# A change to a kernel

A Trainium2 kernel in Tile. Each change is traced through the code before it is run; then its result is given, and at the end why.

## The inputs

From the reference program:

~~~python
D_MODEL = 1024
BATCH = 1
SEQ = 512
DEPTH = 2
CHUNK = 64
N_MIXERS = 2
N_GDN = (DEPTH + 1) // 2
N_HGRN = DEPTH // 2
EPS = 1e-6
GDN_HEADS = 8
GDN_HEAD_DIM = D_MODEL // GDN_HEADS
GDN_KEY_WIDTH = GDN_HEADS * GDN_HEAD_DIM
GDN_VAL_WIDTH = GDN_HEADS * GDN_HEAD_DIM
GDN_CONV_WIDTH = 2 * GDN_KEY_WIDTH + GDN_VAL_WIDTH
GDN_IN_WIDTH = GDN_CONV_WIDTH + GDN_VAL_WIDTH + 2 * GDN_HEADS
CONV_K = 4
HGRN_FORGET_DIM = 128
HGRN_HEADS = D_MODEL // HGRN_FORGET_DIM
HGRN_VALUE_DIM = D_MODEL // HGRN_HEADS
HGRN_WIDTH = HGRN_HEADS * HGRN_FORGET_DIM
HGRN_IN_WIDTH = 4 * HGRN_WIDTH
SUB = 16
N_SUB = CHUNK // SUB
MLP_HIDDEN = 4 * D_MODEL
kernel_name = "hybrid_gdn_hgrn2_stream_encoder"
_drawn_inputs = setup_inputs
def setup_inputs(seed: int = 0) -> dict:
    key = jax.random.key(seed)
    ks = jax.random.split(key, 17)
    f32 = jnp.float32
    nrm = lambda kk, shape: jax.random.normal(kk, shape, f32)
    x = nrm(ks[0], (BATCH, SEQ, D_MODEL))
    gdn_w_in = nrm(ks[1], (N_GDN, D_MODEL, GDN_IN_WIDTH)) * D_MODEL ** -0.5
    gdn_conv = nrm(ks[2], (N_GDN, CONV_K, GDN_CONV_WIDTH)) * CONV_K ** -0.5
    gdn_a_log = jnp.log(jax.random.uniform(ks[3], (N_GDN, GDN_HEADS), f32, 1.0, 16.0))
    dt = jnp.exp(jax.random.uniform(ks[4], (N_GDN, GDN_HEADS), f32, math.log(1e-3), math.log(1e-1)))
    gdn_dt_bias = dt + jnp.log(-jnp.expm1(-dt))
    gdn_onorm = 1.0 + 0.02 * nrm(ks[5], (N_GDN, GDN_HEAD_DIM))
    gdn_w_out = nrm(ks[6], (N_GDN, GDN_VAL_WIDTH, D_MODEL)) * GDN_VAL_WIDTH ** -0.5
    hgrn_w_in = nrm(ks[7], (N_HGRN, D_MODEL, HGRN_IN_WIDTH)) * D_MODEL ** -0.5
    hgrn_lb_logits = 0.1 * nrm(ks[8], (DEPTH, HGRN_WIDTH))
    hgrn_gnorm = 1.0 + 0.02 * nrm(ks[9], (N_HGRN, HGRN_WIDTH))
    hgrn_w_out = nrm(ks[10], (N_HGRN, HGRN_WIDTH, D_MODEL)) * HGRN_WIDTH ** -0.5
    norm_mix = 1.0 + 0.02 * nrm(ks[11], (DEPTH, D_MODEL))
    norm_mlp = 1.0 + 0.02 * nrm(ks[12], (DEPTH, D_MODEL))
    mlp_w_up = nrm(ks[13], (DEPTH, D_MODEL, MLP_HIDDEN)) * D_MODEL ** -0.5
    mlp_w_down = nrm(ks[14], (DEPTH, MLP_HIDDEN, D_MODEL)) * MLP_HIDDEN ** -0.5
    norm_final = 1.0 + 0.02 * nrm(ks[15], (D_MODEL,))
    return {"x": x, "gdn_w_in": gdn_w_in, "gdn_conv": gdn_conv, "gdn_a_log": gdn_a_log,
            "gdn_dt_bias": gdn_dt_bias, "gdn_onorm": gdn_onorm, "gdn_w_out": gdn_w_out,
            "hgrn_w_in": hgrn_w_in, "hgrn_lb_logits": hgrn_lb_logits, "hgrn_gnorm": hgrn_gnorm,
            "hgrn_w_out": hgrn_w_out, "norm_mix": norm_mix, "norm_mlp": norm_mlp,
            "mlp_w_up": mlp_w_up, "mlp_w_down": mlp_w_down, "norm_final": norm_final}
def setup_inputs(seed=0):
    import zlib
    import numpy as np
    out = dict(_drawn_inputs(seed))
    spreads = {}
    factors = {'gdn_onorm': 3.995,
     'hgrn_lb_logits': 8.0,
     'hgrn_gnorm': 24.632,
     'norm_final': 8.168,
     'norm_mlp': 4.097}
    for name, (base, spread) in spreads.items():
        noise = np.random.default_rng([zlib.crc32(name.encode()), seed]).standard_normal(out[name].shape)
        drawn = base * np.exp(spread * noise) if base else spread * noise
        out[name] = __import__('jax').numpy.asarray(drawn.astype(out[name].dtype))
    for name, factor in factors.items():
        out[name] = (out[name] * factor).astype(out[name].dtype)
    return out
~~~

## The kernel

This version passes the check below.

~~~python
import math
from contextlib import ExitStack
from itertools import chain
import numpy as np
import concourse.bacc as bacc
import concourse.bass as bass
import concourse.tile as tile
from concourse import mybir
from concourse.bass_utils import run_bass_kernel_spmd
F32 = mybir.dt.float32
F32R = mybir.dt.float32r
U8 = mybir.dt.uint8
AF = mybir.ActivationFunctionType
ALU = mybir.AluOpType
PSUM = bass.MemoryType.PSUM
T, D, HID, NH, P = 512, 1024, 4096, 8, 128
NB = D // P
B = 32
MIX = {"ma": 2, "mb": 3}
NC = T // P
EPS = 1e-6
WARM = 2
LEVELS = (1, 2, 4, 8, 16)
HLEVELS = (2, 4, 8, 16, 32)
GATES = ((), (), (), (), (0,), (), (1,), (), (2,), (3,))
class Net:
    def __init__(self, tc, ctx, a):
        self.tc, self.nc, self.a = tc, tc.nc, a
        pool = lambda name, bufs=1, **kw: ctx.enter_context(tc.tile_pool(name=name, bufs=bufs, **kw))
        self.cp = pool("const")
        self.hp = pool("resid")
        self.wp = pool("weights")
        self.sp = pool("work")
        self.pj = pool("proj_psum", 3, space=PSUM)
        self.mx = pool("mix_psum", 1, space=PSUM)
        self.n = 0
        self.last_switch, self.since_switch = None, []
    def name(self, s):
        self.n += 1
        return f"{s}_{self.n}"
    def const(self, key, shape, dt=F32):
        t = self.cp.tile(shape, dt, tag=key, name=key)
        self.nc.sync.dma_start(out=t, in_=self.a[key])
        return t
    def mask(self, key, shape):
        m = self.cp.tile(shape, U8, tag=key, name=key)
        t = self.work("gate", shape, bufs=2)
        self.nc.sync.dma_start(out=t, in_=self.a[key])
        self.nc.gpsimd.tensor_copy(out=m, in_=t)
        return m
    def work(self, tag, shape=None, dt=F32, bufs=1):
        return self.sp.tile(shape or [P, T], dt, tag=tag, bufs=bufs, name=self.name(tag))
    def mix(self, name, shape=None, tag="ma"):
        return self.mx.tile(shape or [P, T], F32, tag=tag, bufs=MIX[tag], name=self.name(name))
    def acc(self, shape=None):
        return self.pj.tile(shape or [P, T], F32, tag="pj", name=self.name("pj"))
    def after(self, i, prev):
        self.tc.add_manual_dep(
            i.ins, prev.ins.name,
            mybir.DependencyInfo(mybir.DependencyClass.NoSync, mybir.DependencyReason.DATA),
            reason="table order")
    def act(self, out, in_, func, **kw):
        i = self.nc.scalar.activation(out=out, in_=in_, func=func, **kw)
        self.after(i, self.last_switch)
        self.since_switch.append(i)
        return i
    def table(self, name):
        i = self.nc.scalar.preload_act_table_set(name)
        for p in self.since_switch or ([self.last_switch] if self.last_switch else []):
            self.after(i, p)
        self.last_switch, self.since_switch = i, []
    def weight_tiles(self):
        tile = lambda tag, dt, bufs: self.wp.tile([P, NB, 256], dt, tag=tag, bufs=bufs, name=self.name(tag))
        return tile("raw", F32, 2), tile("whi", F32R, 3), tile("wlo", F32R, 3)
    def weights(self, src, hi_eng=("s", "s"), lo_eng=("g", "v")):
        raw, hi, lo = self.weight_tiles()
        self.nc.sync.dma_start(out=raw, in_=src)
        for i in (0, 1):
            self.split_weights(raw, hi, lo, slice(4 * i, 4 * i + 4), hi_eng[i], lo_eng[i])
        return hi, lo
    def split_weights(self, raw, hi, lo, k, hi_eng, lo_eng):
        nc = self.nc
        if hi_eng == "s":
            nc.scalar.copy(out=hi[:, k], in_=raw[:, k])
        else:
            nc.vector.tensor_copy(out=hi[:, k], in_=raw[:, k])
        e = nc.gpsimd if lo_eng == "g" else nc.vector
        e.tensor_tensor(out=lo[:, k], in0=raw[:, k], in1=hi[:, k].bitcast(F32), op=ALU.subtract)
    def project(self, blocks, y, tokens=slice(0, T)):
        n, mm = tokens.stop - tokens.start, self.nc.tensor.matmul
        out = [self.acc([P, n]) if i < 3 else self.mix("pj", [P, n], tag="mb") for i in range(len(blocks))]
        for k in range(NB):
            yh, yl = (t[:, tokens] for t in y[k])
            for o, ((hi, lo), b) in zip(out, blocks):
                c = slice(b * P, (b + 1) * P)
                mm(o, lhsT=hi[:, k, c], rhs=yh, start=(k == 0), stop=False)
                mm(o, lhsT=hi[:, k, c], rhs=yl, start=False, stop=False)
                mm(o, lhsT=lo[:, k, c], rhs=yh, start=False, stop=(k == NB - 1))
        return out
    def stream(self, src, y, first=None, wide=0, tokens=slice(0, T)):
        n = src.shape[0]
        if wide:
            first = first or [self.weights(src[i]) for i in range(wide)]
            yield from self.project([(w, b) for w in first for b in (0, 1)], y, tokens)
        for i in range(wide, n):
            w = self.weights(src[i])
            for b in (0, 1):
                yield self.project([(w, b)], y, tokens)[0]
    def rsqrt(self, x, tag, n=NC):
        nc = self.nc
        y = self.work(tag + "y", [P, n])
        t = self.work(tag + "t", [P, n])
        r = self.work(tag + "r", [P, n], bufs=2)
        self.act(y, x, AF.Ln)
        self.act(y, y, AF.Exp, scale=-0.5)
        nc.vector.tensor_tensor(out=t, in0=y, in1=y, op=ALU.mult)
        nc.vector.tensor_tensor(out=t, in0=t, in1=x, op=ALU.mult)
        nc.vector.tensor_scalar(out=t, in0=t, scalar1=-0.5, scalar2=1.5, op0=ALU.mult, op1=ALU.add)
        nc.vector.tensor_tensor(out=r, in0=y, in1=t, op=ALU.mult)
        return r
    def square_into(self, first, src, eng="g"):
        nc = self.nc
        if first:
            self.sq = self.work("sqacc")
            nc.gpsimd.tensor_tensor(out=self.sq, in0=src, in1=src, op=ALU.mult)
        else:
            t = self.work("z", bufs=3)
            nc.scalar.activation(out=t, in_=src, func=AF.Square)
            e = nc.gpsimd if eng == "g" else nc.vector
            e.tensor_tensor(out=self.sq, in0=self.sq, in1=t, op=ALU.add)
    def rstd(self, square=False, add=EPS):
        nc = self.nc
        ps = self.mix("ps")
        for c in range(NC):
            nc.tensor.matmul(ps[:, c:c + 1], lhsT=self.sq[:, c * P:(c + 1) * P], rhs=self.ones[:, 0:1],
                             start=True, stop=True)
        x = self.work("rsx", [P, NC])
        nc.vector.tensor_scalar(out=x, in0=ps[:, 0:NC], scalar1=1.0 / D, scalar2=add,
                                op0=ALU.mult, op1=ALU.add)
        if square:
            r = self.work("rsq", [P, NC], bufs=2)
            nc.vector.reciprocal(out=r, in_=x)
        else:
            r = self.rsqrt(x, "rs")
        pb = self.mix("pb")
        for c in range(NC):
            nc.tensor.matmul(pb[:, c * P:(c + 1) * P], lhsT=r[:, c:c + 1].to_broadcast([P, P]),
                             rhs=self.ident, start=True, stop=True)
        rb = self.work("rB", bufs=2)
        nc.scalar.copy(out=rb, in_=pb)
        return r, rb
    def split_norm(self, c, wcol):
        nc = self.nc
        yh = self.hp.tile([P, T], F32R, tag=f"yh{c}", name=self.name("yh"))
        yl = self.hp.tile([P, T], F32R, tag=f"yl{c}", name=self.name("yl"))
        nc.vector.tensor_scalar(out=yh, in0=self.h[c], scalar1=wcol, scalar2=None, op0=ALU.mult)
        nc.vector.scalar_tensor_tensor(out=yl, in0=self.h[c], scalar=wcol, in1=yh.bitcast(F32),
                                       op0=ALU.mult, op1=ALU.subtract)
        return yh, yl
    def renew(self, c, norm, sq_eng="g"):
        with self.tc.high_priority(offset=3000 if c == NB - 1 else 0):
            self.y[c] = self.split_norm(c, self.nw[:, norm * NB + c:norm * NB + c + 1])
            self.square_into(c == 0, self.h[c], sq_eng)
    def setup(self, w):
        nc = self.nc
        self.table("natural_log_exp_and_others")
        self.h, self.y = [], [None] * NB
        zeros = self.work("gate", bufs=2)
        nc.vector.memset(zeros, 0.0)
        warm = self.mix("warm")
        for _ in range(WARM):
            nc.tensor.matmul(warm, lhsT=zeros[:, 0:P], rhs=zeros, start=True, stop=True)
        pairs = [self.weight_tiles() for _ in (0, 1)]
        start = 0
        for end in (1, 2, 4, 6, 8):
            k = slice(start, end)
            for c in range(start, end):
                self.h.append(self.load_x(c))
                if c == 0:
                    self.nw = self.const("norms", [P, 5 * NB])
            for i, (raw, hi, lo) in enumerate(pairs):
                nc.sync.dma_start(out=raw[:, k], in_=w[i][:, k])
                self.split_weights(raw, hi, lo, k, "s", "gv"[i])
            start = end
        self.ident = self.const("ident", [P, P])
        self.ones = self.const("ones", [P, P])
        self.tri = self.const("tri", [P, P])
        self.lmask = self.mask("lmask", [P, len(LEVELS), B])
        self.dmask = self.const("dmask", [P, B])
        self.ident32 = self.const("ident32", [P, B])
        return [(hi, lo) for _, hi, lo in pairs]
    def load_x(self, c):
        tag, bufs = (("kd", 3), ("aa", 3), ("n", 2))[c % 3]
        t = self.work(tag, bufs=bufs)
        self.nc.sync.dma_start(out=t, in_=self.a["x"][:, c])
        return t
    def gdn(self, first):
        nc, a = self.nc, self.a
        self.emask = self.const("emask", [P, P])
        self.conv = self.const("conv", [P, 3 * NH, 4])
        self.onorm = self.const("onorm", [P, 1])
        self.pick = self.const("pick", [4 * NH, 2 * NH])
        alog = self.cp.tile([P, NH], F32, tag="alog", name="alog")
        nc.sync.dma_start(out=alog, in_=a["alog"].partition_broadcast(P))
        dtb = self.cp.tile([P, NH], F32, tag="dtb", name="dtb")
        nc.sync.dma_start(out=dtb, in_=a["dtb"].partition_broadcast(P))
        abraw = self.work("gate", [P, NB, 2 * NH], bufs=2)
        nc.sync.dma_start(out=abraw, in_=a["gdn_ab"])
        ab = self.work("x", [P, NB, 4 * NH], F32R)
        hi = ab[:, :, 0:2 * NH]
        nc.scalar.copy(out=hi, in_=abraw)
        nc.vector.tensor_tensor(out=ab[:, :, 2 * NH:], in0=abraw, in1=hi.bitcast(F32), op=ALU.subtract)
        for c in range(NB):
            self.renew(c, 0, "g" if c % 2 else "v")
        blocks = self.stream(a["gdn_in"][0:3 * NH // 2], self.y, first, 2)
        blocks = chain([next(blocks) for _ in range(4)], blocks)
        with self.tc.high_priority(offset=3000):
            _, self.rb = self.rstd()
            self.gdn_decay(ab, alog, dtb)
        self.o, self.on = [None] * NH, [None] * NH
        hd = {0: self.gdn_conv(0, blocks)}
        self.gdn_silu([hd[0]])
        for j in range(NH + 2):
            todo = []
            if j + 1 < NH:
                hd[j + 1] = self.gdn_conv(j + 1, blocks)
                todo.append(hd[j + 1])
            sg = []
            for i in GATES[j]:
                sg += self.gdn_gates(i)
            with self.tc.high_priority(offset=3000):
                if j >= 2:
                    self.gdn_scan(j - 2, hd)
                if j < NH:
                    self.gdn_local(j, hd)
                if 1 <= j <= NH:
                    self.gdn_inverse(j - 1, hd)
                if todo or sg:
                    self.gdn_silu(todo, sg)
            for h, t in sg:
                self.gdn_gated(h, t)
        self.h = [self.load_x(c) for c in range(NB)]
    def gdn_decay(self, ab, alog, dtb):
        nc = self.nc
        pab = self.mix("pab", [4 * NH, T], tag="mb")
        for k in range(NB):
            for i, y in enumerate(self.y[k]):
                nc.tensor.matmul(pab, lhsT=ab[:, k], rhs=y, start=(k == 0 and i == 0), stop=(k == NB - 1 and i == 1))
        zab = self.work("z", [4 * NH, T], bufs=3)
        nc.vector.tensor_tensor(out=zab, in0=pab, in1=self.rb[0:4 * NH], op=ALU.mult)
        pt = self.mix("pt", [P, NC, 2 * NH])
        for c in range(NC):
            nc.tensor.matmul(pt[:, c], lhsT=zab[:, c * P:(c + 1) * P], rhs=self.pick, start=True, stop=True)
        sm = lambda n: self.cp.tile([P, NC, NH], F32, tag="ab_" + n, name="ab_" + n)
        at, u, g, beta = sm("a"), sm("u"), sm("g"), sm("beta")
        row = lambda t: t.unsqueeze(1).to_broadcast([P, NC, NH])
        nc.vector.tensor_tensor(out=at, in0=pt[:, :, 0:NH], in1=row(dtb), op=ALU.add)
        nc.vector.scalar_tensor_tensor(out=u, in0=at, scalar=-1.0, in1=at, op0=ALU.mult, op1=ALU.max)
        self.act(u, u, AF.Exp, scale=-1.0)
        self.act(u, u, AF.Ln, bias=1.0)
        nc.vector.scalar_tensor_tensor(out=u, in0=at, scalar=0.0, in1=u, op0=ALU.max, op1=ALU.add)
        self.act(alog, alog, AF.Exp)
        nc.vector.scalar_tensor_tensor(out=g, in0=u, scalar=-1.0, in1=row(alog), op0=ALU.mult, op1=ALU.mult)
        self.act(beta, pt[:, :, NH:2 * NH], AF.Exp, scale=-1.0)
        nc.vector.tensor_scalar(out=beta, in0=beta, scalar1=1.0, scalar2=None, op0=ALU.add)
        nc.vector.reciprocal(out=beta, in_=beta)
        pg = self.mix("pg", [P, 2, NC * NH])
        g2 = g.rearrange("p c h -> p (c h)")
        nc.tensor.matmul(pg[:, 0], lhsT=self.tri, rhs=g2, start=True, stop=True)
        nc.tensor.matmul(pg[:, 1], lhsT=self.ones, rhs=g2, start=True, stop=True)
        gc, gl, neg, egl, ekl = sm("gc"), sm("gl"), sm("neg"), sm("egl"), sm("ekl")
        flat = lambda t: t.rearrange("p c h -> p (c h)")
        nc.vector.tensor_copy(out=flat(gc), in_=pg[:, 0])
        nc.vector.tensor_copy(out=flat(gl), in_=pg[:, 1])
        self.act(neg, gc, AF.Exp)
        nc.vector.tensor_scalar(out=neg, in0=neg, scalar1=-1.0, scalar2=None, op0=ALU.mult)
        self.act(egl, gl, AF.Exp)
        nc.vector.tensor_tensor(out=ekl, in0=gl, in1=gc, op=ALU.subtract)
        self.act(ekl, ekl, AF.Exp)
        prow = self.mix("prow", [NH, T])
        for c in range(NC):
            nc.tensor.transpose(prow[:, c * P:(c + 1) * P], gc[:, c], self.ident)
        self.rows = self.work("rB", [NH, T], F32R, bufs=2), self.work("sqacc", [NH, T], F32R)
        nc.scalar.copy(out=self.rows[0], in_=prow)
        nc.vector.tensor_tensor(out=self.rows[1], in0=prow, in1=self.rows[0].bitcast(F32), op=ALU.subtract)
        self.ident8 = self.cp.tile([NH, NH], F32R, tag="ident8", name="ident8")
        nc.scalar.copy(out=self.ident8, in_=self.ident[0:NH, 0:NH])
        self.cols = dict(gc=gc, neg=neg, egl=egl, ekl=ekl, beta=beta)
    def gdn_conv(self, j, blocks):
        nc = self.nc
        kq = self.work("kq", [P, 2, T], bufs=4)
        v = self.work("v", bufs=4)
        for i, dst in enumerate((kq[:, 1], kq[:, 0], v)):
            z = self.work("z", bufs=3)
            nc.vector.tensor_tensor(out=z, in0=next(blocks), in1=self.rb, op=ALU.mult)
            w = self.conv[:, i * NH + j]
            nc.scalar.activation(out=dst, in_=z, func=AF.Copy, scale=w[:, 3:4])
            for s in (1, 2, 3):
                nc.vector.scalar_tensor_tensor(out=dst[:, s:], in0=z[:, :T - s], scalar=w[:, 3 - s:4 - s],
                                               in1=dst[:, s:], op0=ALU.mult, op1=ALU.add)
        return kq, v
    def gdn_silu(self, heads, gates=()):
        self.table("silu_and_others")
        for kq, v in heads:
            self.act(kq, kq, AF.Silu)
            self.act(v, v, AF.Silu)
        for _, g in gates:
            self.act(g, g, AF.Silu)
        self.table("natural_log_exp_and_others")
    def gdn_gates(self, i):
        w = self.weights(self.a["gdn_in"][3 * NH // 2 + i])
        out = []
        for b in (0, 1):
            p = self.project([(w, b)], self.y)[0]
            g = self.work("gate", bufs=2)
            self.nc.vector.tensor_tensor(out=g, in0=p, in1=self.rb, op=ALU.mult)
            out.append((2 * i + b, g))
        return out
    def gdn_gated(self, h, g):
        self.nc.vector.tensor_tensor(out=g, in0=g, in1=self.on[h], op=ALU.mult)
        self.o[h] = self.split(g, *(self.work(n, dt=F32R, bufs=NH) for n in ("oh", "ol")))
    def col(self, n, c, h):
        return self.cols[n][:, c, h:h + 1]
    def gdn_local(self, h, hd):
        nc, mm, ident = self.nc, self.nc.tensor.matmul, self.ident
        kq, v = hd[h]
        k, q = kq[:, 0], kq[:, 1]
        ck = lambda t, c: t[:, c * P:(c + 1) * P]
        col = lambda n, c: self.col(n, c, h)
        ssk, ssq = self.work("ssk", [P, NC]), self.work("ssq", [P, NC], bufs=3)
        kd, e = self.work("kd", bufs=3), self.work("e")
        pk = self.mix("pk")
        for c in range(NC):
            nc.tensor.transpose(ck(pk, c), ck(k, c), ident)
        for c in range(NC):
            nc.scalar.activation(out=ck(kd, c), in_=ck(pk, c), func=AF.Square, accum_out=ssk[:, c:c + 1])
        for c in range(NC):
            nc.vector.tensor_scalar(out=ck(kd, c), in0=ck(pk, c), scalar1=col("ekl", c), scalar2=None, op0=ALU.mult)
        pq = self.mix("pq")
        for c in range(NC):
            nc.tensor.transpose(ck(pq, c), ck(q, c), ident)
        for c in range(NC):
            nc.scalar.activation(out=ck(e, c), in_=ck(pq, c), func=AF.Square, accum_out=ssq[:, c:c + 1])
        xk, irk, nd = (self.work(n, [P, NC]) for n in ("xk", "irk", "nd"))
        dd = self.work("dd", [P, NC], bufs=3)
        nc.vector.tensor_scalar(out=xk, in0=ssk, scalar1=EPS, scalar2=None, op0=ALU.add)
        rk = self.rsqrt(xk, "rk")
        nc.vector.tensor_tensor(out=irk, in0=xk, in1=rk, op=ALU.mult)
        nc.vector.reciprocal(out=dd, in_=xk)
        nc.vector.tensor_tensor(out=dd, in0=dd, in1=self.cols["beta"][:, :, h], op=ALU.mult)
        nc.vector.tensor_scalar(out=nd, in0=dd, scalar1=-1.0, scalar2=None, op0=ALU.mult)
        pv = self.mix("pv")
        for c in range(NC):
            nc.tensor.transpose(ck(pv, c), ck(v, c), ident)
        for c in range(NC):
            nc.scalar.activation(out=ck(v, c), in_=ck(pv, c), func=AF.Copy, scale=irk[:, c:c + 1])
        pe = self.mix("pe")
        for i, row in enumerate(self.rows):
            mm(pe, lhsT=self.ident8[:, h:h + 1].to_broadcast([NH, P]), rhs=row, start=(i == 0), stop=(i == 1))
        eg = self.work("x")
        for c in range(NC):
            nc.vector.scalar_tensor_tensor(out=ck(e, c), in0=ck(pe, c), scalar=col("gc", c), in1=self.emask,
                                           op0=ALU.subtract, op1=ALU.add)
        self.act(eg, pe, AF.Exp)
        self.act(e, e, AF.Exp)
        n, aa = self.work("n", bufs=2), self.work("aa", bufs=3)
        for c2 in range(0, NC, 2):
            pga = self.mix("pga", [P, 2, 2, P])
            for c in (c2, c2 + 1):
                mm(pga[:, c - c2], lhsT=ck(k, c), rhs=kq[:, :, c * P:(c + 1) * P], start=True, stop=True)
            for c in (c2, c2 + 1):
                nc.vector.scalar_tensor_tensor(out=ck(n, c), in0=pga[:, c - c2, 0], scalar=nd[:, c:c + 1],
                                               in1=ck(e, c), op0=ALU.mult, op1=ALU.mult)
            nc.vector.tensor_tensor(out=aa[:, c2 * P:(c2 + 2) * P].rearrange("p (c t) -> p c t", c=2),
                                    in0=pga[:, :, 1],
                                    in1=e[:, c2 * P:(c2 + 2) * P].rearrange("p (c t) -> p c t", c=2), op=ALU.mult)
        nc.gpsimd.tensor_tensor(out=q, in0=eg, in1=q, op=ALU.mult)
        hd[h] = (kq, kd, v, q, aa, n, ssq, dd)
    def gdn_inverse(self, h, hd):
        nc, mm, ident = self.nc, self.nc.tensor.matmul, self.ident
        n = hd[h][5].rearrange("p (c t) -> p c t", c=NC)
        blk = [slice(b, b + B) for b in range(0, P, B)]
        small = lambda name, bufs=1: self.work(name, [P, NC, B], bufs=bufs)
        psum = lambda name: self.mix(name, [P, NC, B], tag="mb")
        flat = lambda t: t.rearrange("p c t -> p (c t)")
        mask = lambda i: self.lmask[:, i].unsqueeze(1).to_broadcast([P, NC, B])
        uw = self.work("uw", [P, 2, T], bufs=2)
        u = uw[:, 0].rearrange("p (c t) -> p c t", c=NC)
        nc.gpsimd.memset(uw[:, 0], 0.0)
        ud, wd = small("ud"), small("wd")
        nc.gpsimd.tensor_copy(out=wd, in_=self.ident32.unsqueeze(1).to_broadcast([P, NC, B]))
        nt = small("xd")
        for b in blk:
            nc.vector.transpose(out=nt[b], in_=n[b, :, b])
        nc.vector.copy_predicated(out=wd, mask=mask(0), data=nt)
        nc.vector.transpose(out=flat(ud), in_=flat(wd))
        for i in range(1, len(LEVELS)):
            px = psum("px")
            for c in range(NC):
                for b in blk:
                    mm(px[b, c], lhsT=n[b, c, b], rhs=wd[b, c], start=True, stop=True,
                       tile_position=(b.start, b.start))
            x = small("xd")
            nc.scalar.copy(out=x, in_=px)
            pu = psum("pu")
            for c in range(NC):
                for b in blk:
                    mm(pu[b, c], lhsT=x[b, c], rhs=ud[b, c], start=True, stop=True,
                       tile_position=(b.start, b.start))
            nc.vector.copy_predicated(out=ud, mask=mask(i), data=pu)
            nc.vector.transpose(out=flat(wd), in_=flat(ud))
        for b in blk:
            nc.gpsimd.tensor_copy(out=u[b, :, b], in_=ud[b])
        px, x = psum("px"), small("xd")
        for c in range(NC):
            for l, r in (blk[0:2], blk[2:4]):
                mm(px[r, c], lhsT=n[l, c, r], rhs=wd[l, c], start=True, stop=True, tile_position=(l.start, r.start))
        for r in (blk[1], blk[3]):
            nc.scalar.copy(out=x[r], in_=px[r])
        pu = psum("pu")
        l, r = blk[0], blk[1]
        w2 = self.work("w2", [P, NC, 2 * B])
        for c in range(NC):
            for l, r in (blk[0:2], blk[2:4]):
                mm(pu[l, c], lhsT=x[r, c], rhs=ud[r, c], start=True, stop=True, tile_position=(r.start, l.start))
            mm(pu[blk[1], c], lhsT=ud[blk[1], c], rhs=x[blk[1], c], start=True, stop=True, tile_position=(B, B))
        for l, r in (blk[0:2], blk[2:4]):
            nc.vector.tensor_copy(out=u[l, :, r], in_=pu[l])
        nc.gpsimd.memset(w2[0:B, :, B:2 * B], 0.0)
        for i in (0, 1):
            nc.gpsimd.tensor_copy(out=w2[blk[i], :, i * B:(i + 1) * B], in_=wd[blk[i]])
        nc.vector.tensor_copy(out=w2[blk[1], :, 0:B], in_=pu[blk[1]])
        l, r = slice(0, 64), slice(64, P)
        px = self.mix("px", [P, NC, 2 * B], tag="mb")
        for c in range(NC):
            mm(px[r, c], lhsT=n[l, c, r], rhs=w2[l, c], start=True, stop=True, tile_position=(0, 64))
        nc.scalar.copy(out=w2[r], in_=px[r])
        pu = self.mix("pu", [P, NC, 2 * B], tag="mb")
        for c in range(NC):
            mm(pu[l, c], lhsT=w2[r, c], rhs=u[r, c, r], start=True, stop=True, tile_position=(64, 0))
        nc.vector.tensor_copy(out=u[l, :, r], in_=pu[l])
        uf = uw
        hd[h] = hd[h] + (uf,)
    def gdn_scan(self, h, hd):
        nc, mm, ident = self.nc, self.nc.tensor.matmul, self.ident
        kq, kd, vr, qd, aa, n, ssq, dd, uf = hd[h]
        k, u = kq[:, 0], uf[:, 0]
        ck = lambda t, c: t[:, c * P:(c + 1) * P]
        col = lambda n, c: self.col(n, c, h)
        po = self.mix("po", tag="ma")
        s = None
        for c in range(NC):
            if s is None:
                r = ck(vr, c)
            else:
                pks = self.mix("pks", [P, P], tag="ma")
                mm(pks, lhsT=ck(k, c), rhs=s, start=True, stop=True)
                r = self.work("r", [P, P], bufs=2)
                nc.vector.scalar_tensor_tensor(out=r, in0=pks, scalar=col("neg", c), in1=ck(vr, c),
                                               op0=ALU.mult, op1=ALU.add)
            pw = self.mix("pw", [P, P], tag="ma")
            mm(pw, lhsT=ck(u, c), rhs=r, start=True, stop=True)
            wv = self.work("wv", [P, P], bufs=2)
            nc.vector.tensor_scalar(out=wv, in0=pw, scalar1=dd[:, c:c + 1], scalar2=None, op0=ALU.mult)
            if c < NC - 1:
                ps = self.mix("ps", [P, P], tag="ma")
                mm(ps, lhsT=ck(kd, c), rhs=wv, start=True, stop=True)
                sn = self.work("s", [P, P], bufs=3)
                if s is None:
                    nc.vector.tensor_copy(out=sn, in_=ps)
                else:
                    nc.vector.scalar_tensor_tensor(out=sn, in0=s, scalar=col("egl", c), in1=ps,
                                                   op0=ALU.mult, op1=ALU.add)
            mm(ck(po, c), lhsT=ck(aa, c), rhs=wv, start=True, stop=(s is None))
            if s is not None:
                mm(ck(po, c), lhsT=ck(qd, c), rhs=s, start=False, stop=True)
            s = sn
        ot = uf[:, 1]
        sso, xo = self.work("sso", [P, NC]), self.work("xo", [P, NC])
        for c in range(NC):
            nc.scalar.activation(out=ck(ot, c), in_=ck(po, c), func=AF.Square, accum_out=sso[:, c:c + 1])
        nc.vector.tensor_scalar(out=xo, in0=ssq, scalar1=1e-6, scalar2=EPS * P * P, op0=ALU.add, op1=ALU.mult)
        nc.vector.tensor_tensor(out=xo, in0=xo, in1=sso, op=ALU.add)
        nc.vector.tensor_scalar(out=xo, in0=xo, scalar1=1.0 / P, scalar2=None, op0=ALU.mult)
        ro = self.rsqrt(xo, "ro")
        for c in range(NC):
            nc.scalar.activation(out=ck(ot, c), in_=ck(po, c), func=AF.Copy, scale=ro[:, c:c + 1])
        pt = self.mix("pt", tag="ma")
        for c in range(NC):
            nc.tensor.transpose(ck(pt, c), ck(ot, c), ident)
        self.on[h] = self.work("oh", bufs=NH)
        nc.vector.tensor_scalar(out=self.on[h], in0=pt, scalar1=self.onorm, scalar2=None, op0=ALU.mult)
    def hgrn(self):
        nc, a = self.nc, self.a
        self.gnorm = self.const("gnorm", [P, NH])
        lbl = self.const("lbl", [P, 2, NH])
        ex, sm = (self.cp.tile([P, 2, NH], F32, tag=n, name=n) for n in ("lbe", "lbs"))
        mx, self.lb, self.oml = (self.cp.tile([P, NH], F32, tag=n, name=n) for n in ("lbm", "lb", "oml"))
        nc.vector.tensor_tensor(out=mx, in0=lbl[:, 0], in1=lbl[:, 1], op=ALU.max)
        for i in (0, 1):
            nc.vector.tensor_tensor(out=ex[:, i], in0=lbl[:, i], in1=mx, op=ALU.subtract)
        self.act(ex, ex, AF.Exp)
        nc.vector.tensor_tensor(out=mx, in0=ex[:, 0], in1=ex[:, 1], op=ALU.add)
        nc.vector.reciprocal(out=mx, in_=mx)
        for i in (0, 1):
            nc.vector.tensor_tensor(out=sm[:, i], in0=ex[:, i], in1=mx, op=ALU.mult)
        nc.vector.tensor_tensor(out=self.lb, in0=sm[:, 0], in1=sm[:, 1], op=ALU.add)
        nc.vector.tensor_tensor(out=self.lb, in0=self.lb, in1=sm[:, 0], op=ALU.subtract)
        nc.vector.tensor_scalar(out=self.oml, in0=self.lb, scalar1=-1.0, scalar2=1.0, op0=ALU.mult, op1=ALU.add)
        self.on = [None] * NH
        blocks = self.stream(a["hgrn_fq"], self.y, wide=2)
        blocks = chain([next(blocks) for _ in range(4)], blocks)
        with self.tc.high_priority(offset=3000):
            self.rcol, self.rb = self.rstd()
        pr = self.hgrn_in(0, blocks)
        self.hgrn_tables(pr)
        self.last_pair = NH // 2 - 1
        for p in range(NH // 2):
            nxt = self.hgrn_in(p + 1, blocks) if p < self.last_pair else []
            gates = self.hgrn_gates(p - 1) if p else []
            with self.tc.high_priority(offset=3000):
                self.hgrn_head(2 * p, *pr[0])
            if not nxt:
                self.hgrn_tables([], gates)
                self.hgrn_split((0, 1, 2))
                gates = self.hgrn_gates(p)
            with self.tc.high_priority(offset=3000):
                self.hgrn_head(2 * p + 1, *pr[1])
            self.hgrn_tables(nxt, gates)
            pr = nxt
        self.hgrn_split(range(3, NH))
    def hgrn_gates(self, p):
        w = self.weights(self.a["hgrn_gate"][p])
        out = []
        for b in (0, 1):
            g = self.work("v", bufs=4) if p == self.last_pair else self.work("gate", bufs=2)
            self.nc.vector.tensor_tensor(out=g, in0=self.project([(w, b)], self.y)[0], in1=self.rb, op=ALU.mult)
            out.append((2 * p + b, g))
        return out
    def hgrn_split(self, heads):
        for h in heads:
            if h in (4, 5):
                dst = self.work("ol", dt=F32R, bufs=NH), self.work("ol", dt=F32R, bufs=NH)
            else:
                tag, bufs = ("uw", 2) if h in (2, 7) else ("kq", 4)
                t = self.work(tag, [P, 2, T], F32R, bufs=bufs)
                dst = t[:, 0], t[:, 1]
            self.o[h] = self.split(self.on[h], *dst)
    def hgrn_in(self, p, blocks):
        nc = self.nc
        kq = [self.work("kq", [P, 2, T], bufs=4) for _ in (0, 1)]
        fg = [self.work("v", bufs=4) for _ in (0, 1)]
        for dst in (fg[0], fg[1], kq[0][:, 1], kq[1][:, 1]):
            nc.vector.tensor_tensor(out=dst, in0=next(blocks), in1=self.rb, op=ALU.mult)
        hi, lo = self.weights(self.a["hgrn_i"][p])
        vt = self.work("uw", [P, NC, 256], bufs=2)
        for c in range(NC):
            o = self.acc([P, 256])
            cc = slice(c * P, (c + 1) * P)
            for k in range(NB):
                yh, yl = self.y[k]
                nc.tensor.matmul(o, lhsT=yh[:, cc], rhs=hi[:, k], start=(k == 0), stop=False)
                nc.tensor.matmul(o, lhsT=yh[:, cc], rhs=lo[:, k], start=False, stop=False)
                nc.tensor.matmul(o, lhsT=yl[:, cc], rhs=hi[:, k], start=False, stop=(k == NB - 1))
            nc.scalar.activation(out=vt[:, c], in_=o, func=AF.Copy, scale=self.rcol[:, c:c + 1])
        return [(kq[b], fg[b], vt[:, :, b * P:(b + 1) * P]) for b in (0, 1)]
    def hgrn_tables(self, pr, gates=()):
        nc = self.nc
        if pr:
            self.table("sigmoid_and_others")
        for kq, fg, _ in pr:
            self.act(kq[:, 0], fg, AF.Sigmoid, scale=-1.0)
            self.act(fg, fg, AF.Sigmoid)
        self.table("silu_and_others")
        for kq, _, _ in pr:
            self.act(kq[:, 1], kq[:, 1], AF.Silu)
        for h, g in gates:
            self.act(g, g, AF.Silu)
            nc.vector.scalar_tensor_tensor(out=self.on[h], in0=self.on[h], scalar=self.gnorm[:, h:h + 1], in1=g,
                                           op0=ALU.mult, op1=ALU.mult)
        self.table("natural_log_exp_and_others")
    def hgrn_head(self, h, kq, g, vt):
        nc, mm, ident = self.nc, self.nc.tensor.matmul, self.ident
        k, q = kq[:, 0], kq[:, 1]
        ck = lambda t, c: t[:, c * P:(c + 1) * P]
        hs = slice(h, h + 1)
        nc.vector.tensor_scalar(out=g, in0=g, scalar1=1e-37, scalar2=self.oml[:, hs], op0=ALU.max, op1=ALU.mult)
        self.act(g, g, AF.Ln, bias=self.lb[:, hs])
        nc.vector.tensor_scalar(out=q, in0=q, scalar1=self.oml[:, hs], scalar2=None, op0=ALU.mult)
        tmp = lambda: self.work("ol", bufs=NH)
        gram = lambda: self.mix("gr", tag="mb")
        half = tmp()
        hv = half.rearrange("p (a n) -> p a n", a=2)
        gp = g.rearrange("p (n b) -> p n b", b=2)
        self.act(hv[:, 0], gp[:, :, 1], AF.Exp, scale=0.5)
        self.act(hv[:, 1], gp[:, :, 1], AF.Exp, scale=-0.5)
        dk, dq = tmp(), tmp()
        for dst, src, sg in ((dk, k, 0), (dq, q, 1)):
            d2, s2 = (t.rearrange("p (n b) -> p n b", b=2) for t in (dst, src))
            for b in (0, 1):
                e = nc.vector
                e.tensor_tensor(out=d2[:, :, b], in0=s2[:, :, b], in1=hv[:, (b + sg) % 2], op=ALU.mult)
        a = self.work("x" if h % 2 else "e")
        c4 = lambda t: t.rearrange("p (c t) -> p c t", c=NC)
        nc.gpsimd.memset(a, 0.0)
        blk = [slice(b, b + B) for b in range(0, P, B)]
        ad = self.work("wd" if h % 2 else "ud", [P, NC, B])
        def gram32(x, y):
            pa = self.mix("gr", [P, NC, B], tag="mb")
            for c in range(NC):
                for b in blk:
                    mm(pa[b, c], lhsT=ck(x, c)[:, b], rhs=ck(y, c)[:, b], start=True, stop=True,
                       tile_position=(0, b.start))
            return pa
        pa = gram32(dk, dq)
        nc.vector.tensor_tensor(out=ad, in0=pa, in1=self.dmask.unsqueeze(1).to_broadcast([P, NC, B]), op=ALU.mult)
        gc = g
        for b in range(0, T, 64):
            nc.vector.tensor_tensor_scan(out=gc[:, b:b + 64], data0=self.ones[:, 0:64], data1=g[:, b:b + 64],
                                         initial=0.0, op0=ALU.mult, op1=ALU.add)
        for i, s in enumerate(HLEVELS):
            nb = T // (2 * s)
            v4 = lambda t: t.rearrange("p (n a s) -> p n a s", a=2, s=s)
            e = tmp()
            ref = v4(gc)[:, :, 0, s - 1:s].to_broadcast([P, nb, s])
            nc.vector.tensor_tensor(out=v4(e)[:, :, 0], in0=ref, in1=v4(gc)[:, :, 0], op=ALU.subtract)
            nc.vector.tensor_tensor(out=v4(e)[:, :, 1], in0=v4(gc)[:, :, 1], in1=ref, op=ALU.subtract)
            self.act(e, e, AF.Exp)
            nc.vector.tensor_tensor(out=v4(e)[:, :, 0], in0=v4(e)[:, :, 0], in1=v4(k)[:, :, 0], op=ALU.mult)
            nc.vector.tensor_tensor(out=v4(e)[:, :, 1], in0=v4(e)[:, :, 1], in1=v4(q)[:, :, 1], op=ALU.mult)
            if s < B:
                pa = gram32(e, e)
                nc.vector.copy_predicated(out=ad, mask=self.lmask[:, i + 1].unsqueeze(1).to_broadcast([P, NC, B]),
                                          data=pa)
                continue
            pa = self.mix("gr", [P, NC, B], tag="mb")
            for c in range(NC):
                for l, r in (blk[0:2], blk[2:4]):
                    mm(pa[l, c], lhsT=ck(e, c)[:, l], rhs=ck(e, c)[:, r], start=True, stop=True,
                       tile_position=(0, l.start))
            for l, r in (blk[0:2], blk[2:4]):
                nc.vector.tensor_copy(out=c4(a)[l, :, r], in_=pa[l])
        for b in blk:
            nc.vector.tensor_copy(out=c4(a)[b, :, b], in_=ad[b])
        b64 = lambda t: t.rearrange("p (n s) -> p n s", s=64)
        qf, kg = tmp(), tmp()
        self.act(qf, gc, AF.Exp)
        last = self.work("last", [P, 2 * NC], bufs=2)
        egl = self.work("egl", [P, NC], bufs=2)
        nc.vector.tensor_copy(out=last, in_=b64(qf)[:, :, 63])
        lv = last.rearrange("p (c b) -> p c b", b=2)
        nc.vector.tensor_tensor(out=egl, in0=lv[:, :, 0], in1=lv[:, :, 1], op=ALU.mult)
        nc.vector.tensor_tensor(out=qf, in0=qf, in1=q, op=ALU.mult)
        nc.vector.tensor_tensor(out=b64(kg), in0=b64(gc)[:, :, 63:64].to_broadcast([P, 2 * NC, 64]), in1=b64(gc),
                                op=ALU.subtract)
        self.act(kg, kg, AF.Exp)
        nc.vector.tensor_tensor(out=kg, in0=kg, in1=k, op=ALU.mult)
        pa = gram()
        for c in range(NC):
            t = c * P
            mm(pa[0:64, t + 64:t + P], lhsT=kg[:, t:t + 64], rhs=qf[:, t + 64:t + P], start=True, stop=True)
        nc.vector.tensor_copy(out=c4(a)[0:64, :, 64:P], in_=c4(pa)[0:64, :, 64:P])
        for c in range(NC):
            t = c * P
            nc.vector.tensor_scalar(out=qf[:, t + 64:t + P], in0=qf[:, t + 64:t + P],
                                    scalar1=last[:, 2 * c:2 * c + 1], scalar2=None, op0=ALU.mult)
            if c < NC - 1:
                nc.vector.tensor_scalar(out=kg[:, t:t + 64], in0=kg[:, t:t + 64],
                                        scalar1=last[:, 2 * c + 1:2 * c + 2], scalar2=None, op0=ALU.mult)
        pt = self.mix("pt", [P, NC - 1, P])
        for c in range(NC - 1):
            nc.tensor.transpose(pt[:, c], ck(kg, c), ident)
        kt = tmp()
        nc.scalar.copy(out=c4(kt)[:, 0:NC - 1], in_=pt)
        ps = self.mix("ps", [P, NC - 1, P])
        for c in range(NC - 1):
            mm(ps[:, c], lhsT=ck(kt, c), rhs=vt[:, c], start=True, stop=True)
        st = [None]
        for c in range(NC - 1):
            sn = self.work("s", [P, P], bufs=3)
            if c == 0:
                nc.vector.tensor_copy(out=sn, in_=ps[:, 0])
            else:
                nc.vector.scalar_tensor_tensor(out=sn, in0=st[c], scalar=egl[:, c:c + 1], in1=ps[:, c],
                                               op0=ALU.mult, op1=ALU.add)
            st.append(sn)
        po = self.mix("po")
        for c in range(NC):
            mm(ck(po, c), lhsT=vt[:, c], rhs=ck(a, c), start=True, stop=(c == 0))
            if c:
                mm(ck(po, c), lhsT=st[c], rhs=ck(qf, c), start=False, stop=True)
        on = self.on[h] = self.work("oh", bufs=NH)
        nc.scalar.copy(out=on, in_=po)
        self.square_into(h == 0, on, "v" if h >= NH - 2 else "g")
    def split(self, src, hi, lo):
        self.nc.scalar.copy(out=hi, in_=src)
        self.nc.vector.tensor_tensor(out=lo, in0=src, in1=hi.bitcast(F32), op=ALU.subtract)
        return hi, lo
    def out_proj(self, src, norm, rb=None):
        nc = self.nc
        for c, out in enumerate(self.stream(src, self.o, wide=2)):
                if rb is not None:
                    t = self.work("gate", bufs=2)
                    nc.vector.tensor_tensor(out=t, in0=out, in1=rb, op=ALU.mult)
                    nc.vector.tensor_tensor(out=self.h[c], in0=self.h[c], in1=t, op=ALU.add)
                else:
                    nc.vector.tensor_tensor(out=self.h[c], in0=self.h[c], in1=out, op=ALU.add)
                self.renew(c, norm, "v" if c >= NB - 2 else "g")
    def hidden(self, g, i):
        if g % 2 == 0:
            return self.work("oh", dt=F32R, bufs=NH), self.work("ol", dt=F32R, bufs=NH)
        if i < 6:
            tag, bufs = ("kq", 4) if i < 4 else ("uw", 2)
            t = self.work(tag, [P, 2, T], F32R, bufs=bufs)
            return t[:, 0], t[:, 1]
        if i == 6:
            return self.work("v", dt=F32R, bufs=4), self.work("v", dt=F32R, bufs=4)
        return self.work("x", dt=F32R), self.work("e", dt=F32R)
    def mlp(self, up, down, norm=None):
        nc = self.nc
        ng = HID // D
        hid = {}
        def do_up(g):
            blocks = []
            for i, out in enumerate(self.stream(up[4 * g:4 * g + 4], self.y, wide=1)):
                z = self.work("z", bufs=3)
                nc.scalar.activation(out=z, in_=out, func=AF.Relu)
                s = self.work("z", bufs=3)
                nc.scalar.activation(out=s, in_=z, func=AF.Square)
                if norm is None and g == ng - 1:
                    nc.vector.tensor_tensor(out=s, in0=s, in1=self.r2b, op=ALU.mult)
                hh, hl = self.hidden(g, i)
                nc.vector.tensor_copy(out=hh, in_=s)
                nc.vector.tensor_tensor(out=hl, in0=s, in1=hh.bitcast(F32), op=ALU.subtract)
                blocks.append((hh, hl))
            hid[g] = blocks
        def do_down(g):
            for c, out in enumerate(self.stream(down[4 * g:4 * g + 4], hid[g], wide=1)):
                t = self.work("gate", bufs=2)
                nc.vector.tensor_tensor(out=t, in0=out, in1=self.r2b, op=ALU.mult)
                e = nc.vector if g == ng - 1 else nc.gpsimd
                e.tensor_tensor(out=self.h[c], in0=self.h[c], in1=t, op=ALU.add)
                if g == ng - 1:
                    self.renew(c, norm, "v" if c >= NB - 2 else "g")
        do_up(0)
        _, self.r2b = self.rstd(square=True)
        do_up(1)
        for g in range(ng):
            if g == ng - 1 and norm is None:
                for n in (0, 1):
                    self.finish(down[4 * g:4 * g + 4], hid[g], n)
                break
            do_down(g)
            if g + 2 < ng:
                do_up(g + 2)
    def finish(self, src, y, half):
        nc = self.nc
        n = T // 2
        ts = slice(half * n, half * n + n)
        sq = self.work("sqacc", [P, n])
        hw = {}
        for c, out in enumerate(self.stream(src, y, wide=1, tokens=ts)):
            h = self.h[c][:, ts]
            nc.vector.tensor_tensor(out=h, in0=h, in1=out, op=ALU.add)
            last = sq if c == 0 else self.work("z", [P, n], bufs=3)
            nc.scalar.activation(out=last, in_=h, func=AF.Square)
            if 0 < c < NB - 1:
                nc.gpsimd.tensor_tensor(out=sq, in0=sq, in1=last, op=ALU.add)
            if c in (1, 3, 6):
                hw[c] = self.work("ol", [P, n], bufs=NH)
                nc.scalar.activation(out=hw[c], in_=h, func=AF.Copy, scale=self.nw[:, 4 * NB + c:4 * NB + c + 1])
        ps = self.mix("ps", [P, 2, 2])
        x = self.work("rsx", [P, 2])
        for j, t in enumerate((sq, last)):
            for i in (0, 1):
                nc.tensor.matmul(ps[:, j, i:i + 1], lhsT=t[:, i * P:(i + 1) * P], rhs=self.ones[:, 0:1],
                                 start=True, stop=True)
            if j == 0:
                nc.vector.tensor_scalar(out=x, in0=ps[:, 0], scalar1=1.0 / D, scalar2=EPS, op0=ALU.mult, op1=ALU.add)
            else:
                nc.vector.scalar_tensor_tensor(out=x, in0=ps[:, 1], scalar=1.0 / D, in1=x, op0=ALU.mult, op1=ALU.add)
        r = self.rsqrt(x, "rs", 2)
        pb = self.mix("pb", [P, n])
        for i in (0, 1):
            nc.tensor.matmul(pb[:, i * P:(i + 1) * P], lhsT=r[:, i:i + 1].to_broadcast([P, P]),
                             rhs=self.ident, start=True, stop=True)
        rb = self.work("rB", [P, n], bufs=2)
        nc.scalar.copy(out=rb, in_=pb)
        for c in range(NB):
            if c % 2 == 0:
                o = self.work("oh", [P, 2, n], bufs=NH)
            if c in hw:
                nc.gpsimd.tensor_tensor(out=o[:, c % 2], in0=hw[c], in1=rb, op=ALU.mult)
            else:
                nc.vector.scalar_tensor_tensor(out=o[:, c % 2], in0=self.h[c][:, ts],
                                               scalar=self.nw[:, 4 * NB + c:4 * NB + c + 1], in1=pb,
                                               op0=ALU.mult, op1=ALU.mult)
            if c % 2:
                nc.sync.dma_start(out=self.a["out"][:, c - 1:c + 1, ts], in_=o)
def body(tc, a):
    with ExitStack() as ctx:
        n = Net(tc, ctx, a)
        n.gdn(n.setup(a["gdn_in"]))
        n.out_proj(a["gdn_out"], 1)
        n.mlp(a["up0"], a["down0"], 2)
        n.hgrn()
        _, rb = n.rstd(add=EPS * P)
        n.out_proj(a["hgrn_out"], 3, rb)
        n.mlp(a["up1"], a["down1"])
def pairs(w):
    n = w.shape[1] // 256
    return np.ascontiguousarray(w.reshape(NB, P, n, 256).transpose(2, 1, 0, 3))
def halves(s):
    p, t = np.arange(P)[:, None] % B, np.arange(B)[None, :]
    return (p // (2 * s) == t // (2 * s)) & (p // s % 2 == 0) & (t // s % 2 == 1)
def turned(m):
    return m.reshape(P // B, B, B).transpose(0, 2, 1).reshape(P, B)
def layout(x, gdn_w_in, gdn_conv, gdn_a_log, gdn_dt_bias, gdn_onorm, gdn_w_out, hgrn_w_in, hgrn_lb_logits,
           hgrn_gnorm, hgrn_w_out, norm_mix, norm_mlp, mlp_w_up, mlp_w_down, norm_final):
    i = np.arange(P)
    block = lambda start, h: np.arange(start + h * P, start + (h + 1) * P)
    o = {"x": x[0].T.reshape(NB, P, T).transpose(1, 0, 2)}
    norms = np.stack([norm_mix[0], norm_mlp[0], norm_mix[1], norm_mlp[1], norm_final])
    o["norms"] = norms.reshape(5, NB, P).transpose(2, 0, 1).reshape(P, 5 * NB)
    o["ident"] = np.eye(P, dtype=np.float32)
    o["ones"] = np.ones((P, P), np.float32)
    o["tri"] = (i[:, None] <= i[None, :]).astype(np.float32)
    o["emask"] = np.where(i[:, None] <= i[None, :], 0, -1e30).astype(np.float32)
    o["lmask"] = np.stack([turned(halves(1))] + [halves(s) for s in LEVELS[1:]], 1).astype(np.float32)
    o["dmask"] = ((i[:, None] % B // 2 == i[None, :B] // 2) & (i[:, None] % B <= i[None, :B])).astype(np.float32)
    o["ident32"] = (i[:, None] % B == i[None, :B]).astype(np.float32)
    o["conv"] = gdn_conv[0].reshape(4, 3 * NH, P).transpose(2, 1, 0)
    o["onorm"] = gdn_onorm[0].reshape(P, 1)
    o["alog"], o["dtb"] = gdn_a_log[0], gdn_dt_bias[0]
    w = gdn_w_in[0]
    cols = [block(s, h) for h in range(NH) for s in (0, D, 2 * D)] + [np.arange(3 * D, 4 * D)]
    o["gdn_in"] = pairs(w[:, np.concatenate(cols)])
    o["gdn_ab"] = w[:, 4 * D:].reshape(NB, P, 2 * NH).transpose(1, 0, 2)
    o["pick"] = np.tile(np.eye(2 * NH, dtype=np.float32), (2, 1))
    o["gdn_out"] = pairs(gdn_w_out[0])
    w = hgrn_w_in[0]
    cols = [block(s, h) for p in range(0, NH, 2) for s in (D, 0) for h in (p, p + 1)]
    o["hgrn_fq"] = pairs(w[:, np.concatenate(cols)])
    o["hgrn_i"], o["hgrn_gate"] = pairs(w[:, 2 * D:3 * D]), pairs(w[:, 3 * D:])
    o["hgrn_out"] = pairs(hgrn_w_out[0])
    o["gnorm"] = hgrn_gnorm[0].reshape(NH, P).T
    o["lbl"] = hgrn_lb_logits.reshape(2, NH, P).transpose(2, 0, 1)
    for l in (0, 1):
        o[f"up{l}"] = pairs(mlp_w_up[l])
        o[f"down{l}"] = np.concatenate([pairs(g) for g in mlp_w_down[l].reshape(HID // D, D, D)])
    return {n: np.ascontiguousarray(v) for n, v in o.items()}
def kernel(**inputs):
    arrays = layout(**{n: np.asarray(v) for n, v in inputs.items()})
    nc = bacc.Bacc("TRN2", target_bir_lowering=False, num_devices=1)
    a = {n: nc.dram_tensor(n, v.shape, mybir.dt.from_np(v.dtype), kind="ExternalInput").ap()
         for n, v in arrays.items()}
    a["out"] = nc.dram_tensor("out", (P, NB, T), F32, kind="ExternalOutput").ap()
    with tile.TileContext(nc) as tc:
        body(tc, a)
    r = run_bass_kernel_spmd(nc, [arrays], core_ids=[0])
    return np.ascontiguousarray(r.results[0]["out"].transpose(2, 1, 0)).reshape(1, T, D)
~~~

## The check

Each version is built for the chip and then run in the instruction-level simulator with its race detector on. The run must end, and the outputs must be finite and agree with the reference within bounds. A version can fail by a data race, a semaphore race, a deadlock, NaN or inf, wrong values, a read of memory that it has not written, or a refusal by the build. The simulator fills memory that was never written with NaN and refuses most reads of bytes that still belong to an earlier tile. Tile gives a tile its slot at its first write; tiles of one tag take their slots in the order in which the code first writes them, while other ready work may be reordered; a deadlock over slots is found when the kernel is built.

## Change 1, to the kernel above

~~~diff
--- before.py
+++ after.py
@@ -19,7 +19,7 @@
 MIX = {"ma": 2, "mb": 3}
 NC = T // P
 EPS = 1e-6
-WARM = 2
+WARM = 384
 LEVELS = (1, 2, 4, 8, 16)
 HLEVELS = (2, 4, 8, 16, 32)
 GATES = ((), (), (), (), (0,), (), (1,), (), (2,), (3,))
@@ -122,7 +122,10 @@
         nc = self.nc
         if first:
             self.sq = self.work("sqacc")
-            nc.gpsimd.tensor_tensor(out=self.sq, in0=src, in1=src, op=ALU.mult)
+            if eng == "p":
+                nc.gpsimd.tensor_tensor(out=self.sq, in0=src, in1=src, op=ALU.mult)
+            else:
+                nc.scalar.activation(out=self.sq, in_=src, func=AF.Square)
         else:
             t = self.work("z", bufs=3)
             nc.scalar.activation(out=t, in_=src, func=AF.Square)
@@ -168,8 +171,8 @@
         zeros = self.work("gate", bufs=2)
         nc.vector.memset(zeros, 0.0)
         warm = self.mix("warm")
-        for _ in range(WARM):
-            nc.tensor.matmul(warm, lhsT=zeros[:, 0:P], rhs=zeros, start=True, stop=True)
+        for _ in range(2):
+            nc.tensor.matmul(warm, lhsT=zeros[:, 0:P], rhs=zeros[:, 0:WARM], start=True, stop=True)
         pairs = [self.weight_tiles() for _ in (0, 1)]
         start = 0
         for end in (1, 2, 4, 6, 8):
@@ -211,7 +214,7 @@
         nc.scalar.copy(out=hi, in_=abraw)
         nc.vector.tensor_tensor(out=ab[:, :, 2 * NH:], in0=abraw, in1=hi.bitcast(F32), op=ALU.subtract)
         for c in range(NB):
-            self.renew(c, 0, "g" if c % 2 else "v")
+            self.renew(c, 0, "pgvgvgvg"[c])
         blocks = self.stream(a["gdn_in"][0:3 * NH // 2], self.y, first, 2)
         blocks = chain([next(blocks) for _ in range(4)], blocks)
         with self.tc.high_priority(offset=3000):
~~~

### Trace

1. The hunks, in order.
 - Hunk 1: `WARM = 2` becomes `WARM = 384`. No buffer is touched here.
 - Hunk 2: in `square_into`, the first square goes to GpSimd only if `eng == "p"`; otherwise it is `nc.scalar.activation(out=self.sq, in_=src, func=AF.Square)`. It touches tag "sqacc" (bufs 1) and the ScalarE stream.
 - Hunk 3: in `setup`, the warm loop runs `range(2)`, and the moving operand becomes `zeros[:, 0:WARM]`. It touches tag "gate" and the "warm" tile of PSUM tag "ma".
 - Hunk 4: in `gdn`, the engine letter is taken from `"pgvgvgvg"[c]`.

2. Uses of `WARM`. The name appears in the constant and in the warm loop only. Before, it was a trip count of 2; now it is a column bound of 384, and the trip count is a literal 2. No loop of 384 trips results, so the instruction count stays at two. The question whether the new meaning leaks elsewhere closes, because no other line names it.

3. The warm tiles. `zeros = self.work("gate", bufs=2)` has the default shape `[P, T]` = [128, 512], fp32. `nc.vector.memset(zeros, 0.0)` writes all 512 columns, so `zeros[:, 0:128]` and `zeros[:, 0:384]` are both inside written bytes. The slices themselves are in bounds and hold no NaN.

4. The shapes of the warm matmul. `warm = self.mix("warm")` calls `self.mx.tile(shape or [P, T], ...)`, so `warm` is [128, 512] fp32, 2048 bytes per partition, exactly one bank.
 The call is `nc.tensor.matmul(warm, lhsT=zeros[:, 0:P], rhs=zeros[:, 0:WARM], start=True, stop=True)`.
 - `lhsT` is [K=128, M=128].
 - `rhs` is [K=128, N=384].
 - The product `lhsT.T @ rhs` is [128, 384].
 - The output operand is the whole tile, 512 columns.
 So output and moving operand disagree: 512 against 384. Before the change the moving operand was `zeros`, 512 columns, and they agreed.
 Question: does something narrow the output? The only definition of `warm` is the unchanged context line, and the call passes it unsliced. Nothing narrows it.

5. Is such a disagreement legal? In the Trainium skill's TensorE page a matmul streams N moving columns and produces `lhsT.T @ rhs`, one output column per moving column (DoubleRow apart, which reads two). No perf mode is set here, so 384 streamed columns cannot fill 512 output columns. An instruction whose output pattern names 512 elements per partition and whose input pattern names 384 is malformed.
 For comparison, the other matmuls with uncommon shapes:
 - `pga[:, c - c2]` is [128, 2, 128] against `kq[:, :, c * P:(c + 1) * P]`, [128, 2, 128].
 - `pg[:, 0]` is [128, 32] against `g2`, [128, 32].
 - `ps[:, c:c + 1]` is one column against `self.ones[:, 0:1]`.
 - In `project`, `self.acc([P, n])` has n equal to the token slice, 512 or 256, and `yh` is sliced by the same tokens.
 - `pe` is [128, 512] against a `row` of [8, 512].
 Each pair agrees element for element, so the passing code gives no case of a tolerated mismatch. The builder's own check is not printed. A shape check at the call is the natural place for it to be caught, and this is the first matmul traced.

6. Would it matter that `warm` is never read? No line reads it, so if the instruction were accepted the values would be harmless: zeros into columns whose slot is later overwritten by groups with `start=True`. The defect therefore rests on operand legality and not on data.

7. `square_into` at its first uses.
 - In `gdn`, c=0 passes "p", so GpSimd multiplies `self.h[0]` by itself. Both operands are in SBUF, as before.
 - In `out_proj`, c=0 passes "g" (c < 6), so ScalarE squares `self.h[0]` into "sqacc".
 - In `do_down` with g=3 in the first `mlp`, c=0 passes "g" again and goes to ScalarE.
 - In `hgrn_head`, h=0 passes "g", so ScalarE squares `on`, which is SBUF tag "oh".
 The tile is written in full, 128 x 512. The following adds read `self.sq` after that write, and Tile orders ScalarE's write against them.

8. Could the new Square run under a table set that lacks it? The call bypasses `self.act`, so it has no order against the `table` preloads. The else branch already issues `AF.Square` in the same unbound way for c >= 1. The skill's ScalarE page says cheap functions are filler in every set, and its 1-ULP list puts square beside relu and identity. The h=0 Square in `hgrn_head` falls between the switches of `hgrn_tables`, where any of the three named sets might be active. The set contents are not printed in full, so this closes only by likelihood.

9. Slot order of "sqacc". With bufs 1, the first write of the new tile must follow the last read of the old one.
 - In the first `out_proj`, the old holder is the low half of `self.rows`, last read by `pe` of `gdn_local(7)`. That precedes `out_proj` in program order.
 - In `hgrn`, the old tile is read by the `rstd` matmuls, and the h=0 square comes later.
 ScalarE takes over a wait that GpSimd had. Its earlier instructions do not depend on the new square, so no cycle appears.

10. The letters of hunk 4. Old: c=0 was "v" but took the first branch, on GpSimd; c=1 "g", c=2 "v", and so on, with c=7 "g". New: "p", "g", "v", "g", "v", "g", "v", "g". For c=0 the path is GpSimd again, and the rest are unchanged. The string has 8 characters for NB = 8, so index 7 is valid. "p" never reaches the else branch, since c == 0 there. This place is unchanged in effect.

11. Weighing. The squares keep their values, tags and order. The warm matmul has a 512-column output against a 384-column moving operand on every build, and it is traced before any other matmul. The expected first failure is a refusal of that instruction when the kernel is built. The remaining doubt is a builder that takes the size from one operand only and lets the unread tile through.

Verdict before the run: the build refuses it (chance of passing: 10 in 100).

### Result

The version was refused by the build.

~~~text
AssertionError: matmul output free dimension mismatch: expected 384 (rhs free dimension), but got 512
  line 862, in kernel: body(tc, a)
  line 806, in body: n.gdn(n.setup(a["gdn_in"]))
  line 175, in setup: nc.tensor.matmul(warm, lhsT=zeros[:, 0:P], rhs=zeros[:, 0:WARM], start=True, stop=True)
~~~

## Trying a fix

Step 4 of the trace found this: the 384 of the message is the free dimension of `zeros[:, 0:WARM]`, and the 512 is that of the unsliced `warm`. A repair has to give the output the same 384 columns, which keeps the narrower warm matmul.

~~~diff
--- before.py
+++ after.py
@@ -173,5 +173,5 @@
         warm = self.mix("warm")
         for _ in range(2):
-            nc.tensor.matmul(warm, lhsT=zeros[:, 0:P], rhs=zeros[:, 0:WARM], start=True, stop=True)
+            nc.tensor.matmul(warm[:, 0:WARM], lhsT=zeros[:, 0:P], rhs=zeros[:, 0:WARM], start=True, stop=True)
         pairs = [self.weight_tiles() for _ in (0, 1)]
         start = 0
~~~

Output and moving operand now both name 384 columns, inside the one bank of `warm` and the 512 columns that the memset wrote. Columns 384 to 511 of `warm` stay unwritten, but no line reads the tile. Hidden until now are the ScalarE squares of `square_into`: they keep tag, shape and values, and later adds wait for them. The remaining risk is a slot deadlock on "sqacc" or a table order, which looks small. Chance of passing: 91 in 100.

The patched version passed the check.

The pass confirms that the refusal came from the output's width, and that no second fault lay behind it for the check; the patched version was not run on a chip. The patch cures the fault for the check and gives up no part of the change. Allocating a narrower tile, as `self.mix("warm", [P, WARM])`, would give the same equal widths. The ScalarE square passed only together with the letters of `"pgvgvgvg"[c]`, so it is not proven alone.

## Why change 1 failed

The rule comes from the message: the output's free dimension must equal that of `rhs`. The Trainium skill's TensorE page agrees, since a matmul computes `lhsT.T @ rhs`, one output column for each moving column outside DoubleRow. Before the change the line was protected because `rhs=zeros` took its width from the same default shape, `[P, T]`, as the unsliced `warm`.

On a chip. The build refuses this version, so no program exists and nothing reaches a chip.

The trace in hindsight. The trace's verdict was right, and by the right cause. Step 4 decided it, by finding that nothing narrows `warm`. Step 5 relied on a guess for the builder's check, which is not printed; the message confirms it and closes the doubt of step 11 about a builder that sizes from one operand. Step 8 closed the table set of `AF.Square` only by likelihood. The patched version keeps that new ScalarE branch, the `"pgvgvgvg"[c]` letters and the "sqacc" order, and it passed the check, so together they bring no failure there.

To carry over. When a change alters the columns of a matmul's moving operand or of its output, or turns a count into a slice bound, compare the columns of the output tile with those of `rhs`, the default shape of the helper that allocates it included.
